# A change to a kernel

A Trainium2 kernel in Tile. Each change is traced through the code before it is run; then its result is given, and at the end why.

## The inputs

From the reference program:

~~~python
D_MODEL = 1024
BATCH = 1
SEQ = 512
DEPTH = 1
A_HEADS = 8
A_LAT = 128
A_HEAD_DIM = 64
IDX_HEADS = 8
IDX_DIM = 64
TOPK_MAX = 256
B_HEADS = 8
B_KV_HEADS = 2
B_HEAD_DIM = 64
WINDOW = 128
BLOCK = 128
N_BUCKETS = 32
MAX_DISTANCE = 128
N_BIAS_HEADS = A_HEADS + B_HEADS
N_GROUPS = 4
EXPERTS_PER_GROUP = 8
N_EXPERTS = N_GROUPS * EXPERTS_PER_GROUP
EXPERT_TOPK = 2
D_EXPERT = 256
ALPHA = (2 * DEPTH) ** 0.25
BETA = (8 * DEPTH) ** -0.25
LN_EPS = 1e-5
RMS_EPS = 1e-6
IN_WIDTHS = (A_HEADS * A_LAT, A_LAT, IDX_HEADS * IDX_DIM, IDX_DIM, IDX_HEADS,
             B_HEADS * B_HEAD_DIM, B_KV_HEADS * B_HEAD_DIM, B_KV_HEADS * B_HEAD_DIM, D_MODEL, D_MODEL)
IN_WIDTH = (A_HEADS * A_LAT + A_LAT + IDX_HEADS * IDX_DIM + IDX_DIM + IDX_HEADS
            + B_HEADS * B_HEAD_DIM + 2 * B_KV_HEADS * B_HEAD_DIM + 2 * D_MODEL)
kernel_name = "hybrid_dsa_swa_sink_hmoe_deepnorm"
_drawn_inputs = setup_inputs
def setup_inputs(seed: int = 0) -> dict:
    key = jax.random.key(seed)
    ks = jax.random.split(key, 20)
    f32 = jnp.float32
    def nrm(k, shape, scale):
        return jax.random.normal(k, shape, f32) * scale
    a_width = A_HEADS * A_HEAD_DIM
    b_width = B_HEADS * B_HEAD_DIM
    return {
        "x": nrm(ks[0], (BATCH, SEQ, D_MODEL), 1.0),
        "w_in": nrm(ks[1], (DEPTH, D_MODEL, IN_WIDTH), D_MODEL ** -0.5),
        "kv_norm_g": 1.0 + nrm(ks[2], (DEPTH, A_LAT), 0.02),
        "w_uv": nrm(ks[3], (DEPTH, A_HEADS, A_LAT, A_HEAD_DIM), A_LAT ** -0.5),
        "w_branch_a": nrm(ks[4], (DEPTH, a_width, D_MODEL), a_width ** -0.5),
        "sinks": nrm(ks[5], (DEPTH, B_HEADS), 0.5),
        "w_branch_b": nrm(ks[6], (DEPTH, b_width, D_MODEL), b_width ** -0.5),
        "w_out": nrm(ks[7], (DEPTH, D_MODEL, D_MODEL), BETA * D_MODEL ** -0.5),
        "rel_bias": nrm(ks[8], (N_BUCKETS, N_BIAS_HEADS), 0.5),
        "ln1_g": 1.0 + nrm(ks[9], (DEPTH, D_MODEL), 0.02),
        "ln1_b": nrm(ks[10], (DEPTH, D_MODEL), 0.02),
        "w_group": nrm(ks[11], (DEPTH, D_MODEL, N_GROUPS), D_MODEL ** -0.5),
        "b_group": nrm(ks[12], (DEPTH, N_GROUPS), 0.01),
        "w_router": nrm(ks[13], (DEPTH, D_MODEL, N_EXPERTS), D_MODEL ** -0.5),
        "b_router": nrm(ks[14], (DEPTH, N_EXPERTS), 0.01),
        "w_gate": nrm(ks[15], (DEPTH, N_EXPERTS, D_MODEL, D_EXPERT), D_MODEL ** -0.5),
        "w_up": nrm(ks[16], (DEPTH, N_EXPERTS, D_MODEL, D_EXPERT), D_MODEL ** -0.5),
        "w_down": nrm(ks[17], (DEPTH, N_EXPERTS, D_EXPERT, D_MODEL), BETA * D_EXPERT ** -0.5),
        "ln2_g": 1.0 + nrm(ks[18], (DEPTH, D_MODEL), 0.02),
        "ln2_b": nrm(ks[19], (DEPTH, D_MODEL), 0.02),
    }
def setup_inputs(seed=0):
    import zlib
    import numpy as np
    out = dict(_drawn_inputs(seed))
    spreads = {}
    factors = {'kv_norm_g': 8.0,
     'sinks': 161.165,
     'b_group': 18.506,
     'b_router': 23.113,
     'ln2_g': 24.559,
     'ln2_b': 24.033,
     'w_branch_b': 3.843}
    for name, (base, spread) in spreads.items():
        noise = np.random.default_rng([zlib.crc32(name.encode()), seed]).standard_normal(out[name].shape)
        drawn = base * np.exp(spread * noise) if base else spread * noise
        out[name] = __import__('jax').numpy.asarray(drawn.astype(out[name].dtype))
    for name, factor in factors.items():
        out[name] = (out[name] * factor).astype(out[name].dtype)
    return out
~~~

## The kernel

This version passes the check below. Parts that the changes do not touch are left out, as marked.

~~~python
import functools
import math
from contextlib import ExitStack
import concourse.bass as bass
import concourse.tile as tile
from concourse import mybir
from concourse.masks import make_identity
from concourse._compat import with_exitstack
F32 = mybir.dt.float32
F32R = mybir.dt.float32r
BF16 = mybir.dt.bfloat16
I32 = mybir.dt.int32
AF = mybir.ActivationFunctionType
ALU = mybir.AluOpType
AX = mybir.AxisListType
PSUM = bass.MemoryType.PSUM
DRAM = bass.MemoryType.DRAM
P = 128
D = 1024
T = 512
NB = 4
KC = 8
NE = 32
CAP = 64
NEG = -float(2.0 ** 100)
GONE = -3.0e38
ALPHA = 2.0 ** 0.25
LN_EPS = 1e-5
RMS_EPS = 1e-6
PAGES = 20
WARM = 14
OV_AT = 8
LOOP_AT = 15
PRE = [3, 6]
WO_PRE = {9: 8, 15: 16}
ORDER = ["k", "i0", "i1", "i2", "i3", "t0", "t1", "t2", "t3", "K", "b0", "g0", "b1", "g1", "b2", "g2", "b3", "g3",
         "q0", "q1", "q2", "q3", "g4", "q4", "g5", "q5", "g6", "q6", "g7", "q7"] + [f"g{i}" for i in range(8, 16)]
TILES = [n for n in ORDER if n[0] != "t"]
SWA_AT = "g3"
DSA_FILL = (1, 1)
@with_exitstack
def block_kernel(ctx: ExitStack, tc: tile.TileContext, xT, x, w_tm, w_in, w_uv, w_br, w_out, relb, oh,
                 kv_g, sinks, ln1_g, ln1_b, ln1_t, w_rt, b_rt, w_up, w_dn, ln2_g, ln2_b, out):
    nc = tc.nc
    const = ctx.enter_context(tc.tile_pool(name="const", bufs=1))
    dram = ctx.enter_context(tc.tile_pool(name="dram", bufs=1, space=DRAM))
    psum = ctx.enter_context(tc.tile_pool(name="psum", bufs=1, space=PSUM))
    small = ctx.enter_context(tc.tile_pool(name="small", bufs=4))
    pages = ctx.enter_context(tc.tile_pool(name="pages", bufs=1))
    def bank(tag, bufs):
        return psum.tile([P, 512], F32, name=tag, tag=tag, bufs=bufs)
    def mm_bank():
        return bank("mm", 2)
    def qk_bank():
        return bank("qk", 2)
    def tr_bank():
        return bank("tr", 2)
    def pv_bank():
        return bank("pv", 2)
    def page(dt, name):
        return pages.tile([P, 2048], dt, name=name, tag="pg", bufs=PAGES)
    def temp(dt, name, tag="ms"):
        return pages.tile([P, 512], dt, name=name, tag=tag, bufs={"ms": 4, "lg": 6, "pt": 6}[tag])
    def bcast(src, n):
        return bass.AP(tensor=src.tensor, offset=src.offset, ap=[[0, P], [1, n]])
    def split(raw, hi, lo):
        nc.scalar.activation(hi, raw, AF.Copy)
        nc.vector.tensor_sub(lo, raw, hi.bitcast(F32))
    def mm3(o, a, b, start, stop):
        nc.tensor.matmul(o, a[0], b[0], start=start, stop=False)
        nc.tensor.matmul(o, a[0], b[1], start=False, stop=False)
        nc.tensor.matmul(o, a[1], b[0], start=False, stop=stop)
    raws, tiles = {}, {}
    at = {"load": 0, "split": 0}
    def w_load_upto(n):
        while at["load"] < min(n, len(TILES) // 2):
            i = at["load"]
            raws[i] = page(F32, "wraw")
            if i == 0:
                nc.sync.dma_start(raws[i][:, 0:1024], w_in[i][:, 0:1024])
            else:
                nc.sync.dma_start(raws[i], w_in[i])
            at["load"] += 1
    def w_split_upto(n):
        while at["split"] < min(n, len(TILES)):
            i = at["split"]
            w_load_upto(i // 2 + 1)
            hl = page(F32R, "whl")
            split(raws[i // 2][:, (i % 2) * 1024:(i % 2 + 1) * 1024], hl[:, 0:1024], hl[:, 1024:2048])
            v = hl.rearrange("p (s k c) -> p s k c", s=2, k=KC)
            tiles[i] = (v[:, 0], v[:, 1])
            at["split"] += 1
# ... lines 93 to 118 left out
    def fill(n):
        for _ in range(n):
            done.add(next(steps, None))
    def need(name):
        while name not in done:
            fill(1)
    iot = const.tile([P, T], F32, name="iot")
    nc.gpsimd.iota(iot, pattern=[[1, T]], base=1, channel_multiplier=0, allow_small_or_imprecise_dtypes=True)
    part1 = const.tile([P, 1], F32, name="part1")
    nc.gpsimd.iota(part1, pattern=[[0, 1]], base=1, channel_multiplier=1, allow_small_or_imprecise_dtypes=True)
    before = const.tile([P, P], BF16, name="before")
    nc.vector.tensor_scalar(before, iot[:, 0:P], part1, None, op0=ALU.is_gt)
    ones = const.tile([P, P], BF16, name="ones")
    nc.vector.memset(ones, 1.0)
    rank4 = const.tile([P, 4], F32, name="rank4")
    nc.vector.tensor_scalar(rank4, iot[:, 0:4], -1.0, 5.0, op0=ALU.mult, op1=ALU.add)
    info = const.tile([P, NB, 16, 5], BF16, name="info")
# ... lines 136 to 138 left out
    ident = const.tile([P, P], F32, name="ident")
    make_identity(nc, ident)
    identr = const.tile([P, P], F32R, name="identr")
    nc.vector.tensor_copy(identr, ident)
    tri = const.tile([P, P], F32, name="tri")
    nc.gpsimd.memset(tri, 0.0)
    nc.gpsimd.affine_select(out=tri, in_=tri, pattern=[[-1, P]], compare_op=ALU.is_ge, fill=NEG, base=0,
                            channel_multiplier=1)
    warm = temp(BF16, "warm")
    nc.vector.memset(warm, 0.0)
    relx = small.tile([33, 16], F32, name="relx", bufs=1)
# ... lines 150 to 152 left out
    dra = dram.tile([8, 640], F32, name="dra")
    drb = dram.tile([8, 384], F32, name="drb")
    ska = dram.tile([8, P, 256], F32, name="ska")
    skb = dram.tile([8, P, 512], F32, name="skb")
# ... lines 157 to 178 left out
    kvg = const.tile([P, P], F32, name="kvg")
    nc.sync.dma_start(kvg, bcast(kv_g, P))
    snk = const.tile([P, 8], F32, name="snk")
    nc.sync.dma_start(snk, bcast(sinks, 8))
    tmraw = page(F32, "tmraw")
    nc.sync.dma_start(tmraw, w_tm)
    pgV = page(F32, "pgV")
    ckv = pgV[:, 0:512].rearrange("p (b c) -> p b c", b=NB)
    vb = pgV[:, 512:1024].rearrange("p (b c) -> p b c", b=NB)
    widx = const.tile([P, NB, 8], F32, name="widx")
    def stack_heads(src_ps, n, scale, h, dst):
        for s in range(2):
            t = dst[(2 * h + s) // 4][:, ((2 * h + s) % 4) * T:((2 * h + s) % 4) * T + n]
            src = src_ps[s * 64:(s + 1) * 64, :n]
            nc.scalar.activation(t[0:64], src, AF.Copy, scale=scale)
            nc.vector.scalar_tensor_tensor(t[64:128], src, scale, t[0:64].bitcast(F32), op0=ALU.mult,
                                           op1=ALU.subtract)
    def stack_keys(src, t, s):
        a, b = (slice(z * 64, (z + 1) * 64) for z in (s, 1 - s))
        nc.scalar.activation(t[a, 0], src, AF.Copy)
        nc.vector.tensor_sub(t[a, 1], src, t[a, 0].bitcast(F32))
        nc.sync.dma_start(t[b].bitcast(F32), t[a].bitcast(F32))
    pgA = page(F32R, "pgA")
    pgB = page(F32R, "pgB")
    kidx = pgA[:, 0:1024].rearrange("p (s t) -> p s t", s=2)
    ckvT = pgB[:, 0:1024].rearrange("p (s t) -> p s t", s=2)
    ckh = pgB[:, 1024:1536].rearrange("p (b c) -> p b c", b=NB)
    ckl = pgB[:, 1536:2048].rearrange("p (b c) -> p b c", b=NB)
    msk = {3: pgA[:, 1024:1536], 2: pgA[:, 1536:1920], 1: const.tile([P, 256], F32R, name="msk1")}
    wT = temp(F32, "wT")
    tmh = page(F32R, "tmh")
    tml = page(F32R, "tml")
    tmhv = tmh.rearrange("p (k c) -> p k c", k=KC)
    tmlv = tml.rearrange("p (k c) -> p k c", k=KC)
    qs = [page(F32R, "qs") for _ in range(2)]
    raw_kv = temp(F32, "rawkv", "lg")
    ms4 = small.tile([P, NB], F32, name="ms4", bufs=1)
    def post_k(_, ps):
        stack_keys(ps[0:64], kidx, 0)
        nc.scalar.activation(wT[64:72], ps[64:72], AF.Copy, scale=8.0 ** -0.5)
    def post_t(b, ps):
        nc.scalar.activation(raw_kv[:, b * P:(b + 1) * P], ps[:, 0:128], AF.Copy)
        nc.scalar.activation(vb[:, b], ps[:, 128:256], AF.Copy)
        sq = small.tile([P, P], F32, name="sq", bufs=1)
        nc.scalar.activation(sq, raw_kv[:, b * P:(b + 1) * P], AF.Square, accum_out=ms4[:, b:b + 1])
    post["k"] = post_k
    post["i"] = lambda i, ps: stack_heads(ps, 384, 1.0, i, qs)
    post["t"] = post_t
    need("k")
    for a, n, h in ((0, 512, 0), (512, 128, 0), (640, 384, 8)):
        pr = qk_bank()
        nc.tensor.matmul(pr[0:8, 0:n], relx[:, h:h + 8], ohp[0:33, a:a + n], start=True, stop=True)
        nc.vector.tensor_copy(rows[0:8, a:a + n], pr[0:8, 0:n])
    nc.gpsimd.dma_start(dra, rows[0:8, 0:640])
    nc.gpsimd.dma_start(drb, rows[0:8, 640:1024])
    need("i0")
    tp = tr_bank()
    for b in range(NB):
        nc.tensor.transpose(tp[:, b * 8:b * 8 + 8], wT[64:72, b * P:(b + 1) * P], ident[64:72, 64:72])
    nc.vector.tensor_copy(widx, tp[:, 0:32].rearrange("p (b h) -> p b h", b=NB))
    pgS = page(F32, "pgS")
    score = {1: pgS[:, 0:256], 2: pgS[:, 256:640], 3: pgS[:, 640:1152]}
    def index_score(b, h):
        n = (b + 1) * P
# ... lines 243 to 247 left out
        nc.tensor.matmul(ps[:, :n], lh, kidx[:, 1, :n], start=False, stop=True)
        rl = temp(F32, "rl")
        nc.scalar.activation(rl[:, :n], ps[:, :n], AF.Relu, scale=0.125)
        if h == 0:
# ... lines 252 to 265 left out
    def topk_steps():
        for b in range(1, NB):
            acc = score[b]
            for r in range(16):
                mx = small.tile([P, 8], F32, name="mx8")
                nc.vector.max(out=mx, in_=acc)
                yield 1
                nc.vector.match_replace(out=acc, in_to_replace=mx, in_values=acc, imm_value=GONE)
                yield 1
            nc.vector.tensor_scalar(msk[b], acc, -2.0e38, NEG, op0=ALU.is_gt, op1=ALU.mult)
            yield 1
    tk = topk_steps()
    def topk(n):
        for _ in range(n):
            next(tk, 0)
    def spread(n, row, cols, sk):
        per = 2048 // n
        t = [page(F32, "bias") for _ in range(8 // per)]
        nc.scalar.dma_start(sk, bass.AP(tensor=row.tensor, offset=row.offset + P - 1,
                                        ap=[[cols, 8], [-1, P], [1, n]]))
        for j, pg in enumerate(t):
            nc.scalar.dma_start(pg.rearrange("p (h n) -> p h n", h=per),
                                sk[j * per:(j + 1) * per].rearrange("h p n -> p h n"))
        return [t[h // per][:, (h % per) * n:(h % per + 1) * n] for h in range(8)]
    tgs = []
    def post_g(i, ps):
        if i % 4 == 0:
            tgs.append(page(F32, "tg"))
        c = (i % 4) * T
        nc.scalar.activation(tgs[i // 4][:, c:c + T], ps, AF.Tanh, scale=0.5)
    kbs = []
    def post_K(_, ps):
        pgK = page(F32R, "pgK")
        for g in range(2):
            t = pgK[:, g * 1024:(g + 1) * 1024].rearrange("p (s t) -> p s t", s=2)
            stack_keys(ps[g * 64:(g + 1) * 64], t, g)
            kbs.append(t)
    qb = []
    def post_b(i, ps):
        if i % 2 == 0:
            qb.append(page(F32R, "qb"))
        stack_heads(ps, T, 0.125, i, qb)
# ... lines 308 to 312 left out
    for b in range(NB):
        nc.vector.scalar_tensor_tensor(ckv[:, b], raw_kv[:, b * P:(b + 1) * P], ms4[:, b:b + 1], kvg, op0=ALU.mult,
                                       op1=ALU.mult)
        topk(2)
    fill(4)
    tp = tr_bank()
    for b in range(NB):
        nc.tensor.transpose(tp[:, b * P:(b + 1) * P], ckv[:, b], ident)
    nc.scalar.activation(ckvT[:, 0], tp, AF.Copy)
    nc.vector.tensor_sub(ckvT[:, 1], tp, ckvT[:, 0].bitcast(F32))
    tb_bias = spread(256, drb, 384, ska)
    while SWA_AT not in done:
        fill(1)
        topk(1)
    ybh = page(F32R, "ybh").rearrange("p (i t) -> p i t", i=4)
    ybl = page(F32R, "ybl").rearrange("p (i t) -> p i t", i=4)
    def swa_logits(b):
        n = P if b == 0 else 2 * P
        per = 512 // n
        m8 = small.tile([P, 8], F32, name="m8")
        Ls = []
        for c in range(8 // per):
            psq = qk_bank()
            L = temp(F32, "Lb", "lg")
            for ii in range(per):
                h = c * per + ii
                o = psq[:, ii * n:(ii + 1) * n]
                lh = qb[h // 4][:, (h % 4) * T + b * P:(h % 4) * T + (b + 1) * P]
                ks = slice((b + 1) * P - n, (b + 1) * P)
                nc.tensor.matmul(o, lh, kbs[h // 4][:, 0, ks], start=True, stop=False)
                nc.tensor.matmul(o, lh, kbs[h // 4][:, 1, ks], start=False, stop=True)
            for ii in range(per):
                h = c * per + ii
                Ls.append(L[:, ii * n:(ii + 1) * n])
                nc.vector.tensor_tensor_reduce(Ls[h], psq[:, ii * n:(ii + 1) * n], tb_bias[h][:, 256 - n:], 1.0,
                                               snk[:, h:h + 1], ALU.add, ALU.max, m8[:, h:h + 1])
            fill(1)
            topk(1)
        return Ls, m8
    def swa_probs(b, Ls, m8):
        s8 = small.tile([P, 8], F32, name="s8a")
        nm = small.tile([P, 8], F32, name="nm")
        nc.vector.tensor_scalar(nm, m8, -1.0, None, op0=ALU.mult)
        se = small.tile([P, 8], F32, name="se")
        nc.vector.tensor_add(se, nm, snk)
        for h in range(8):
            nc.scalar.activation(Ls[h], Ls[h], AF.Exp, bias=nm[:, h:h + 1], accum_out=s8[:, h:h + 1])
        nc.scalar.activation(se, se, AF.Exp)
        nc.vector.tensor_add(s8, s8, se)
        nc.vector.reciprocal(s8, s8)
        for h in range(8):
            nc.scalar.activation(Ls[h], Ls[h], AF.Copy, scale=s8[:, h:h + 1])
    def swa_out(b, Ls):
        n = P if b == 0 else 2 * P
        py = pv_bank()
        parts = [(s, g) for s in range(n // P) for g in range(2)]
        pts = {}
        def turn(s, g):
            tp = tr_bank()
            for i in range(4):
                nc.tensor.transpose(tp[:, i * P:(i + 1) * P], Ls[g * 4 + i][:, s * P:(s + 1) * P], ident)
            pt = temp(F32, "ptb", "pt")
            if g == 0:
                nc.scalar.activation(pt, tp, AF.Copy)
            else:
                nc.vector.tensor_copy(pt, tp)
            pts[s, g] = pt
        turn(*parts[0])
        for x in range(len(parts)):
            if x + 1 < len(parts):
                turn(*parts[x + 1])
            fill(1)
# ... lines 385 to 393 left out
    def post_q(h, o):
        if h % 2 == 0:
            ql[h // 2] = page(F32R, "ql").rearrange("p (h s t) -> p h s t", h=2, s=2)
        t = ql[h // 2][:, h % 2]
        nc.scalar.activation(t[:, 0], o, AF.Copy, scale=sc)
        nc.vector.scalar_tensor_tensor(t[:, 1], o, sc, t[:, 0].bitcast(F32), op0=ALU.mult, op1=ALU.subtract)
    post["q"] = post_q
    lg = {0: swa_logits(0)}
    swa_probs(0, *lg[0])
    for b in range(NB):
        if b + 1 < NB:
            lg[b + 1] = swa_logits(b + 1)
            swa_probs(b + 1, *lg[b + 1])
        fill(1)
        topk(2)
        swa_out(b, lg.pop(b)[0])
    topk(200)
    ta_bias = spread(512, dra, 640, skb)
    yah = page(F32R, "yah").rearrange("p (i t) -> p i t", i=4)
    yal = page(F32R, "yal").rearrange("p (i t) -> p i t", i=4)
    split(ckv, ckh, ckl)
    def dsa_logits(h):
        t = ql[h // 2][:, h % 2]
        La, Lb_, Lc = (temp(F32, "La", "lg") for _ in range(3))
        Ls = {0: La[:, 0:128], 1: La[:, 128:384], 2: Lb_[:, 0:384], 3: Lc}
        m4 = small.tile([P, 4], F32, name="ma4")
        for b in range(NB):
            n = (b + 1) * P
            c0 = P if b == 1 else 0
            if b != 1:
                psq = qk_bank()
            o = psq[:, c0:c0 + n]
            tq = slice(b * P, (b + 1) * P)
            nc.tensor.matmul(o, t[:, 0, tq], ckvT[:, 0, :n], start=True, stop=False)
            nc.tensor.matmul(o, t[:, 0, tq], ckvT[:, 1, :n], start=False, stop=False)
            if b:
                nc.tensor.matmul(o, identr, msk[b], start=False, stop=False)
            nc.tensor.matmul(o, t[:, 1, tq], ckvT[:, 0, :n], start=False, stop=True)
            nc.vector.tensor_tensor_reduce(Ls[b], o, ta_bias[h][:, T - n:], 1.0, -3.0e38, ALU.add, ALU.max,
                                           m4[:, b:b + 1])
            if b:
                fill(DSA_FILL[0])
        s4 = small.tile([P, 4], F32, name="sa4")
        nm = small.tile([P, 4], F32, name="nma")
        nc.vector.tensor_scalar(nm, m4, -1.0, None, op0=ALU.mult)
        for b in range(NB):
            nc.scalar.activation(Ls[b], Ls[b], AF.Exp, bias=nm[:, b:b + 1], accum_out=s4[:, b:b + 1])
        nc.vector.reciprocal(s4, s4)
        for b in range(NB):
            if b < 2:
                nc.vector.tensor_scalar(Ls[b], Ls[b], s4[:, b:b + 1], None, op0=ALU.mult)
            else:
                nc.scalar.activation(Ls[b], Ls[b], AF.Copy, scale=s4[:, b:b + 1])
        return Ls
    wuv = pgV[:, 1024:1536].rearrange("p (h d) -> p h d", h=8)
    nc.scalar.dma_start(wuv, w_uv.rearrange("p (h d) -> p h d", h=8))
    oTs = {}
    def dsa_out(h, Ls):
        po = pv_bank()
        grps = ((0,), (1,), (2, 3))
        pts = {}
        def turn(g):
            tp = tr_bank()
            w = 0
            for s in g:
                for b in range(s, NB):
                    nc.tensor.transpose(tp[:, w:w + P], Ls[b][:, s * P:(s + 1) * P], ident)
                    w += P
            ph, pl = temp(F32R, "ptah", "pt"), temp(F32R, "ptal", "pt")
            nc.scalar.activation(ph[:, :w], tp[:, :w], AF.Copy)
            nc.vector.tensor_sub(pl[:, :w], tp[:, :w], ph[:, :w].bitcast(F32))
            pts[g] = (ph, pl)
        turn(grps[0])
        for x in range(3):
# ... lines 468 to 472 left out
            for s in grps[x]:
                n = (NB - s) * P
                mm3(po[:, s * P:], (ckh[:, s], ckl[:, s]), (ph[:, c:c + n], pl[:, c:c + n]), s == 0, s == 3)
                c += n
        oT = temp(F32, "oT")
        nc.scalar.activation(oT, po, AF.Copy)
        oTs[h] = oT
    def dsa_up(i):
        pu = pv_bank()
        for s in range(2):
            nc.tensor.matmul(pu[s * 64:(s + 1) * 64], wuv[:, 2 * i + s], oTs[2 * i + s], start=True, stop=True)
        nc.scalar.activation(yah[:, i], pu, AF.Copy)
        nc.vector.tensor_sub(yal[:, i], pu, yah[:, i].bitcast(F32))
    need("q0")
    lg = {0: dsa_logits(0)}
    for h in range(8):
        if h + 1 < 8:
            need(f"q{h + 1}")
            lg[h + 1] = dsa_logits(h + 1)
        if h and h % 2 == 0:
            dsa_up(h // 2 - 1)
        dsa_out(h, lg.pop(h))
    fill(2)
    dsa_up(3)
# ... lines 497 to 500 left out
    def br_prep(j):
        if j < 8:
            if j % 2 == 0:
                braws[j // 2] = page(F32, "braw")
                nc.sync.dma_start(braws[j // 2], w_br[j // 2])
            bhl = page(F32R, "bhl")
            split(braws[j // 2][:, (j % 2) * 1024:(j % 2 + 1) * 1024], bhl[:, 0:1024], bhl[:, 1024:2048])
            bhls[j] = bhl.rearrange("p (z s k c) -> p z s k c", z=2, s=2, k=4)
    woraw = {}
    def wo_load(i):
        woraw[i] = page(F32, "woraw")
        nc.sync.dma_start(woraw[i], w_out[i])
    def wo_prep(i):
        hi, lo = page(F32R, "woh"), page(F32R, "wol")
        raw = woraw.pop(i)
        for z in range(2):
            c = slice(z * 1024, (z + 1) * 1024)
            split(raw[:, c], hi[:, c], lo[:, c])
        for k in range(KC):
            wo[i, k] = (hi[:, k * 256:(k + 1) * 256], lo[:, k * 256:(k + 1) * 256])
# ... lines 521 to 525 left out
    def load_pieces(n):
        for e, q in pieces[loaded["n"]:n]:
            t = page(F32, "wexp")
            if q < 2:
                nc.sync.dma_start(t, w_up[e, q])
                ups.setdefault(e, []).append(t)
            else:
                nc.sync.dma_start(t, w_dn[e])
                dns[e] = t
        loaded["n"] = max(n, loaded["n"])
    sel = const.tile([P, NB, NE], BF16, name="sel")
    wts = const.tile([P, NB, NE], F32, name="wts")
    key = const.tile([P, NB, NE], F32, name="key")
    lgt = const.tile([P, NB, 36], F32, name="lgt")
    lgm = const.tile([P, NB, NE], F32, name="lgm")
    tops = const.tile([P, 2, NB], F32, name="tops")
    wrt = const.tile([P, KC, 36], F32, name="wrt")
    nc.sync.dma_start(wrt, w_rt.rearrange("p (k c) -> p k c", k=KC))
    ln1c = const.tile([P, 2, KC], F32, name="ln1c")
    nc.sync.dma_start(ln1c, ln1_t.rearrange("p (z k) -> p z k", z=2))
    cst = const.tile([P, 2, 36], F32, name="cst")
    def route_consts():
        brt = temp(F32, "brt")[:, 0:36]
        nc.sync.dma_start(brt, bcast(b_rt, 36))
        bw = temp(F32, "bw")[:, 0:KC * 36].rearrange("p (k c) -> p k c", k=KC)
        nc.vector.tensor_tensor(bw, wrt, ln1c[:, 1, :, None].to_broadcast([P, KC, 36]), ALU.mult)
        nc.vector.tensor_tensor(wrt, wrt, ln1c[:, 0, :, None].to_broadcast([P, KC, 36]), ALU.mult)
        one = temp(F32, "one")[:, 0:P]
        nc.vector.memset(one, 1.0)
        pc = qk_bank()
        for z, w_ in enumerate((wrt, bw)):
            for k in range(KC):
                nc.tensor.matmul(pc[:, z * 36:(z + 1) * 36], one, w_[:, k], start=(k == 0), stop=(k == KC - 1))
        nc.vector.tensor_copy(cst[:, 0], pc[:, 0:36])
        nc.vector.tensor_add(cst[:, 1], pc[:, 36:72], brt)
# ... lines 561 to 601 left out
    def stats(z, st, q):
        nc.vector.bn_stats(st[:, q], z[:, q * T:(q + 1) * T])
    def deviation(st, eps):
        mv = small.tile([P, 2], F32, name="mv")
        nc.vector.bn_aggr(mv, st)
        rs = small.tile([P, 1], F32, name="rs")
        nc.vector.tensor_scalar(rs, mv[:, 1:2], eps, None, op0=ALU.add)
        nc.scalar.activation(rs, rs, AF.Sqrt)
        nc.vector.reciprocal(rs, rs)
        return mv, rs
    def normalise(z, mv, rs):
        sh = small.tile([P, 1], F32, name="sh")
        nc.vector.scalar_tensor_tensor(sh, mv[:, 0:1], -1.0, rs, op0=ALU.mult, op1=ALU.mult)
        nc.scalar.activation(z, z, AF.Identity, scale=rs, bias=sh)
    def scale_shift(z, mv, rs, g, shared=False):
        for q in range(2):
            c = slice(q * T, (q + 1) * T)
            e = nc.gpsimd if shared and q else nc.vector
            if shared:
                e.tensor_mul(z[:, c], z[:, c], g[:, c])
                e.tensor_add(z[:, c], z[:, c], g[:, D + q * T:D + (q + 1) * T])
            else:
                e.scalar_tensor_tensor(z[:, c], z[:, c], mv[:, 0:1], g[:, c], op0=ALU.subtract, op1=ALU.mult)
                e.scalar_tensor_tensor(z[:, c], z[:, c], rs, g[:, D + q * T:D + (q + 1) * T], op0=ALU.mult,
                                       op1=ALU.add)
    plg = qk_bank()[:, 0:NB * 36].rearrange("p (b c) -> p b c", b=NB)
    xts = {}
    def router_turn(b, q):
        tp = tr_bank()
        for k in range(2):
            c = (q * 2 + k) * P
            nc.tensor.transpose(tp[:, k * P:(k + 1) * P], acc[b][:, c:c + P], ident)
        xt = temp(F32, "x1T")
        nc.scalar.activation(xt[:, 0:256], tp[:, 0:256], AF.Copy)
        xts[b, q] = xt
    def router_part(b, q):
        xt = xts.pop((b, q))
        for k in range(2):
            nc.tensor.matmul(plg[:, b], xt[:, k * P:(k + 1) * P], wrt[:, q * 2 + k],
                             start=(b == 0 and q == 0 and k == 0), stop=(q == 3 and k == 1), skip_group_check=True)
    def route(b, mv, rs):
        r = small.tile([P, 4], F32, name="rr", bufs=2)
        nc.vector.tensor_scalar(r[:, 0:1], mv[:, 0:1], -1.0, None, op0=ALU.mult)
        lg = lgt[:, b]
        nc.vector.scalar_tensor_tensor(lg, cst[:, 0], r[:, 0:1], plg[:, b], op0=ALU.mult, op1=ALU.add)
        nc.vector.scalar_tensor_tensor(lg, lg, rs, cst[:, 1], op0=ALU.mult, op1=ALU.add)
        gm = tops[:, 0, b:b + 1]
        nc.vector.tensor_reduce(gm, lg[:, 0:4], axis=AX.X, op=ALU.max)
        gv = small.tile([P, 4], F32, name="gv", bufs=2)
        nc.vector.scalar_tensor_tensor(gv, lg[:, 0:4], gm, rank4, op0=ALU.is_equal, op1=ALU.mult)
        nc.vector.tensor_reduce(r[:, 1:2], gv, axis=AX.X, op=ALU.max)
        nc.vector.tensor_scalar(gv, gv, r[:, 1:2], NEG, op0=ALU.is_lt, op1=ALU.mult)
        nc.vector.tensor_tensor(lgm[:, b].rearrange("p (g e) -> p g e", g=4),
                                lg[:, 4:36].rearrange("p (g e) -> p g e", g=4),
                                gv[:, :, None].to_broadcast([P, 4, 8]), ALU.add)
        mx = small.tile([P, 16], F32, name="mx16", bufs=2)
# ... lines 658 to 660 left out
        s32 = small.tile([P, NE], F32, name="s32", bufs=2)
# ... lines 662 to 664 left out
    def queue(b):
        pp = qk_bank()
        for bb in range(b):
            nc.tensor.matmul(pp[:, 0:NE], ones, sel[:, bb], start=(bb == 0), stop=False)
        nc.tensor.matmul(pp[:, 0:NE], before, sel[:, b], start=(b == 0), stop=True)
        nc.vector.scalar_tensor_tensor(key[:, b], pp[:, 0:NE], 1.0, sel[:, b], op0=ALU.add, op1=ALU.mult)
    def route_weights():
        eg = small.tile([P, NB, 4], F32, name="eg", bufs=1)
        nc.vector.tensor_tensor(eg, lgt[:, :, 0:4], tops[:, 0, :, None].to_broadcast([P, NB, 4]), ALU.subtract)
        nc.scalar.activation(eg, eg, AF.Exp)
        nc.vector.tensor_tensor(wts, lgm, tops[:, 1, :, None].to_broadcast([P, NB, NE]), ALU.subtract)
        nc.scalar.activation(wts, wts, AF.Exp)
        r = small.tile([P, 2, NB], F32, name="wr", bufs=1)
# ... lines 678 to 681 left out
        nc.vector.reciprocal(r[:, 0], r[:, 0])
        nc.vector.tensor_tensor(wts, wts, r[:, 0, :, None].to_broadcast([P, NB, NE]), ALU.mult)
        wp = small.tile([P, NB, 16], F32, name="wp", bufs=1)
        nc.vector.tensor_add(wp, wts[:, :, 0:16], wts[:, :, 16:32])
# ... lines 686 to 689 left out
    tok = const.tile([P, 16], F32, name="tok")
    wsl = const.tile([P, 16], F32, name="wsl")
    idx = const.tile([P, 16], I32, name="idx")
    def slots(i0, i1):
        pi = qk_bank()
        for i in range(i0, i1):
            G = temp(BF16, "G")[:, 0:T].rearrange("p (b s) -> p b s", b=NB)
            kv = key.rearrange("p b (s e) -> p b s e", s=2)[:, :, :, i:i + 1]
            nc.vector.tensor_tensor(G.rearrange("p b (s c) -> p b s c", s=2),
                                    iot[:, None, None, 0:CAP].to_broadcast([P, NB, 2, CAP]),
                                    kv.to_broadcast([P, NB, 2, CAP]), ALU.is_equal)
            for b in range(NB):
                nc.tensor.matmul(pi[:, i * 8:i * 8 + 5], G[:, b], info[:, b, i], start=(b == 0), stop=(b == NB - 1))
        v = small.tile([P, 16, 8], F32, name="sl", bufs=1)
# ... lines 704 to 710 left out
    x1d = dram.tile([T, D], F32, name="x1d")
    first = {0: [pv_bank(), pv_bank()]}
    def places_of(i, b):
        G = temp(F32, "G1")[:, 0:P]
        kv = key[:, b].rearrange("p (s e) -> p s e", s=2)[:, :, i:i + 1]
        nc.vector.tensor_tensor(G.rearrange("p (s c) -> p s c", s=2), iot[:, None, 0:CAP].to_broadcast([P, 2, CAP]),
                                kv.to_broadcast([P, 2, CAP]), ALU.is_equal)
        return G
    def first_gather(i, b):
        G = places_of(i, b)
        for k in range(KC):
            nc.tensor.matmul(first[i][k // 4][:, (k % 4) * P:(k % 4 + 1) * P], acc[b][:, k * P:(k + 1) * P], G,
                             start=(b == 0 and k % 4 == 0), stop=(b == NB - 1 and k % 4 == 3), skip_group_check=True)
    sts = [small.tile([P, 2, 6], F32, name="st") for _ in range(NB)]
    def normed(b):
        mv, rs = deviation(sts[b], LN_EPS)
        route(b, mv, rs)
        normalise(acc[b], mv, rs)
        scale_shift(acc[b], mv, rs, g1, True)
        nc.gpsimd.dma_start(x1d[b * P:(b + 1) * P], acc[b])
    units = [(q, b) for q in range(2) for b in range(NB)] + [(q, b) for b in range(NB) for q in (2, 3)]
    due = {}
    def later(n, f, *args):
        due.setdefault(n, []).append((f, args))
    for n in range(len(units) + 6):
        if n < len(units):
            q, b = units[n]
            if n in (4, 6):
# ... lines 739 to 757 left out
        for f, args in due.pop(n, ()):
            f(*args)
        if n == len(units) + 2:
            first[1] = [mm_bank(), mm_bank()]
            for b in range(3):
                first_gather(1, b)
    first_gather(1, 3)
    def gather(ix, m=P):
        pg = page(F32, "xg")
        nc.gpsimd.memset(pg[:, 0:D], 0.0)
        nc.gpsimd.indirect_dma_start(out=pg[0:m, 0:D], out_offset=None, in_=x1d[:, :],
                                     in_offset=bass.IndirectOffsetOnAxis(ap=ix, axis=0),
                                     bounds_check=T - 1, oob_is_err=False)
        return pg
    def evac_x(banks, o):
        r = []
        for q in range(2):
            c = o[:, q * T:(q + 1) * T]
            nc.scalar.activation(c, banks[q], AF.Copy)
            r += [c[:, k * P:(k + 1) * P] for k in range(4)]
        return r
    def transposed(pg):
        banks = []
        for q in range(2):
            tp = tr_bank()
            for k in range(4):
                c = (q * 4 + k) * P
                nc.tensor.transpose(tp[:, k * P:(k + 1) * P], pg[:, c:c + P], ident)
            banks.append(tp)
        return evac_x(banks, pg[:, D:2 * D])
    def run(parts, n):
        for _ in range(n):
            if parts:
                parts.pop(0)()
    def up_proj(xt, up, ph=None, parts=()):
        n = len(up)
        m = n * CAP
        ph = ph or mm_bank()
        for k in range(KC):
            for s in range(n):
                nc.tensor.matmul(ph[s * 64:(s + 1) * 64], xt[k][:, s * 64:(s + 1) * 64],
                                 up[s][k // 4][:, (k % 4) * T:(k % 4 + 1) * T], start=(k == 0), stop=(k == KC - 1))
            if k >= 2:
                run(parts, 1)
        h = temp(F32, "h")
        nc.scalar.activation(h[:m, 0:256], ph[:m, 0:256], AF.Silu)
        nc.vector.tensor_mul(h[:m, 0:256], h[:m, 0:256], ph[:m, 256:512])
        return h
    def turn_hidden(h, n, parts=()):
        m = n * CAP
        tp = tr_bank()
        for f in range(2):
            nc.tensor.transpose(tp[:, f * m:(f + 1) * m], h[:m, f * P:(f + 1) * P], ident[:m, :m])
        hT = temp(F32, "hT")
        nc.scalar.activation(hT[:, 0:2 * m], tp[:, 0:2 * m], AF.Copy)
        run(parts, KC)
        return hT
    def down_half(hT, dn, hf):
        m = len(dn) * CAP
        py = pv_bank()
        for f in range(2):
            for s in range(len(dn)):
                c = f * m + s * 64
                nc.tensor.matmul(py[s * 64:(s + 1) * 64], hT[:, c:c + 64],
                                 dn[s][:, f * D + hf * T:f * D + (hf + 1) * T], start=(f == 0), stop=(f == 1))
        return py[:m]
    def down_proj(h, dn, w_, parts=()):
        m = len(dn) * CAP
        hT = turn_hidden(h, len(dn), parts)
        r = []
        for hf in range(2):
            py = down_half(hT, dn, hf)
            yh_, yl_ = temp(F32R, "yh", ("lg", "pt")[hf]), temp(F32R, "yl", ("lg", "pt")[hf])
            nc.scalar.activation(yh_[:m], py, AF.Copy, scale=w_)
            nc.vector.scalar_tensor_tensor(yl_[:m], py, w_, yh_[:m].bitcast(F32), op0=ALU.mult, op1=ALU.subtract)
            r.append((yh_[:m], yl_[:m]))
        return r
    def places(tk_, m):
        ct = temp(F32R, "ct", "pt")
        nc.vector.tensor_scalar(ct[:m], iot[:m], tk_, None, op0=ALU.is_equal)
        return ct[:m]
    def combine(ct, y):
        def part(hf, b):
            pc = qk_bank()
            for z in range(2):
                nc.tensor.matmul(pc, ct[:, b * P:(b + 1) * P], y[hf][z], start=(z == 0), stop=(z == 1))
            a = acc[b][:, hf * T:(hf + 1) * T]
            nc.vector.tensor_add(a, a, pc)
        return [functools.partial(part, hf, b) for hf in range(2) for b in range(NB)]
    cnt = const.tile([P, NE], F32, name="cnt")
    ovt = const.tile([P, NE], F32, name="ovt")
    ovi = const.tile([P, NE], F32, name="ovi")
    ovk = const.tile([P, 4, NB], F32, name="ovk")
    novi = const.tile([P, 1], I32, name="novi")
    jc = const.tile([P, 1], F32, name="jc")
    tv = const.tile([P, NB, 2], F32, name="tv")
    for b in range(NB):
        nc.vector.tensor_scalar(tv[:, b, 0:1], part1, float(b * P), None, op0=ALU.add)
    nc.vector.memset(tv[:, :, 1:2], 1.0)
    nc.vector.memset(jc, 1.0)
    def overflow_tiles():
        pn = mm_bank()
        for b in range(NB):
            nc.tensor.matmul(pn[:, 0:NE], ones, sel[:, b], start=(b == 0), stop=(b == NB - 1))
        nc.vector.tensor_copy(cnt, pn[:, 0:NE])
        nc.vector.tensor_scalar(ovt, cnt, float(CAP), None, op0=ALU.is_gt)
        for m in range(2, T // CAP):
            nc.vector.scalar_tensor_tensor(ovt, cnt, float(m * CAP), ovt, op0=ALU.is_gt, op1=ALU.add)
        with nc.allow_low_precision("small whole numbers"):
            nc.vector.tensor_reduce(novi, ovt, axis=AX.X, op=ALU.add)
        o = small.tile([P, NE], F32, name="ov", bufs=1)
        nc.vector.memset(o, 1.0)
        nc.vector.tensor_tensor_scan(ovi, o, ovt, 0.0, op0=ALU.mult, op1=ALU.add)
        nc.vector.tensor_sub(o, ovi, ovt)
        nc.vector.tensor_scalar(o, o, float(CAP), -float(CAP), op0=ALU.mult, op1=ALU.add)
        g = small.tile([P, NB, NE], F32, name="ovg", bufs=1)
        nc.vector.tensor_tensor(g, key, o[:, None, :].to_broadcast([P, NB, NE]), ALU.add)
        nc.vector.scalar_tensor_tensor(g, key, float(CAP), g, op0=ALU.is_gt, op1=ALU.mult)
        nc.vector.tensor_reduce(ovk[:, 0], g, axis=AX.X, op=ALU.max)
        nc.vector.tensor_reduce(ovk[:, 1], g, axis=AX.X, op=ALU.add)
        nc.vector.tensor_sub(ovk[:, 1], ovk[:, 1], ovk[:, 0])
        w2 = small.tile([P, NB, NE], F32, name="ovw", bufs=1)
        for z in range(2):
            nc.vector.tensor_tensor(w2, g, ovk[:, z, :, None].to_broadcast([P, NB, NE]), ALU.is_equal)
            nc.vector.tensor_mul(w2, w2, wts)
            nc.vector.tensor_reduce(ovk[:, 2 + z], w2, axis=AX.X, op=ALU.add)
    def overflow_tile(j):
        o = small.tile([P, NE], F32, name="ov", bufs=1)
        nc.vector.tensor_scalar(o, ovi, j, None, op0=ALU.is_le)
        ef = small.tile([P, 1], F32, name="ef", bufs=1)
        nc.vector.tensor_reduce(ef, o, axis=AX.X, op=ALU.add)
        ei = small.tile([P, 1], I32, name="ei", bufs=1)
        nc.vector.tensor_scalar(ei, ef, float(NE - 1), None, op0=ALU.min)
        er = nc.values_load(ei[0:1, 0:1], engines=[mybir.EngineType.SP], min_val=0, max_val=NE - 1)
        jt = small.tile([P, 1], F32, name="jt", bufs=1)
        if isinstance(j, float):
            nc.vector.memset(jt, j * CAP)
        else:
            nc.vector.tensor_scalar(jt, j, float(CAP), None, op0=ALU.mult)
        kk = small.tile([P, 2, NB], F32, name="ovkk", bufs=1)
        nc.vector.tensor_scalar(kk, ovk[:, 0:2], jt, None, op0=ALU.subtract)
        og, ow = (temp(F32, "og").rearrange("p (z b c) -> p z b c", z=2, b=NB) for _ in range(2))
        nc.vector.tensor_tensor(og, iot[:, None, None, 0:CAP].to_broadcast([P, 2, NB, CAP]),
                                kk[:, :, :, None].to_broadcast([P, 2, NB, CAP]), ALU.is_equal)
        nc.vector.tensor_tensor(ow, og, ovk[:, 2:4, :, None].to_broadcast([P, 2, NB, CAP]), ALU.mult)
        so = small.tile([P, 3], F32, name="ovs", bufs=1)
        for c, m_ in enumerate((og, ow)):
            po = mm_bank()
            for b in range(NB):
                for z in range(2):
                    nc.tensor.matmul(po[0:CAP, 0:2], m_[:, z, b], tv[:, b], start=(b == 0 and z == 0),
                                     stop=(b == NB - 1 and z == 1))
            nc.vector.tensor_copy(so[0:CAP, c:c + 1], po[0:CAP, c:c + 1])
        nc.vector.tensor_scalar(so[0:CAP, 2:3], so[0:CAP, 0:1], 0.0, 4096.0, op0=ALU.is_equal, op1=ALU.mult)
        io = small.tile([P, 1], I32, name="ovi_", bufs=1)
        nc.vector.scalar_tensor_tensor(io[0:CAP], so[0:CAP, 0:1], -1.0, so[0:CAP, 2:3], op0=ALU.add, op1=ALU.add)
        pg = gather(io[0:CAP, 0:1], CAP)
        up = [page(F32, "wup") for _ in range(2)]
        dn = page(F32, "wdn")
        for q in range(2):
            nc.sync.dma_start(up[q], w_up[bass.ds(er, 1), q].rearrange("o p n -> (o p) n"))
        nc.sync.dma_start(dn, w_dn[bass.ds(er, 1)].rearrange("o p n -> (o p) n"))
        return pg, [up], [dn], so[0:CAP, 0:1], so[0:CAP, 1:2]
    xg0 = page(F32, "xg0")
    xt = {i: evac_x(first[i], xg0[:, i * D:(i + 1) * D]) for i in range(2)}
# ... lines 923 to 927 left out
    def stage(w):
        if w == "ov":
            jobs[w] = overflow_tile(0.0)
        else:
            pg = None
            load_pieces(6 * w + 6)
            if w >= 2:
                pg = gather(idx[:, w:w + 1])
            es = (w, w + 16)
            jobs[w] = (pg, [ups[e] for e in es], [dns[e] for e in es], tok[:, w:w + 1], wsl[:, w:w + 1])
    for w in work[:2]:
        stage(w)
    slots(2, 4)
    stage(work[2])
    late = []
    for n, w in enumerate(work):
        if n % 2 == 0 and 4 + n < 16:
            slots(4 + n, 6 + n)
        if n == 2:
            overflow_tiles()
        if n + 3 < len(work):
            stage(work[n + 3])
        if n + 3 == len(work):
            g2 = page(F32, "ln2")
            nc.sync.dma_start(g2[:, 0:D], bcast(ln2_g, D))
            nc.sync.dma_start(g2[:, D:2 * D], bcast(ln2_b, D))
        if w == LOOP_AT:
            nov = nc.values_load(novi[0:1, 0:1], min_val=0, max_val=15)
            with tc.For_i(1, nov, 1):
                pg, up, dn, tk_, w_ = overflow_tile(jc)
                y = down_proj(up_proj(transposed(pg), up), dn, w_)
                run(combine(places(tk_, CAP), y), 8)
                nc.vector.tensor_scalar(jc, jc, 1.0, None, op0=ALU.add)
        pg, up, dn, tk_, w_ = jobs.pop(w)
        h = up_proj(xt.pop(w), up, None if n else pv_bank(), late)
        if n + 1 < len(work):
            ct = places(tk_, len(up) * CAP)
            if work[n + 1] not in xt:
                xt[work[n + 1]] = transposed(jobs[work[n + 1]][0])
            late = combine(ct, down_proj(h, dn, w_, late))
    run(late, 8)
    zs = page(F32, "zs")
    pz = [qk_bank() for _ in range(2)]
    for b in range(NB):
        G = places_of(15, b)
        for hf in range(2):
            nc.tensor.matmul(pz[hf], G, acc[b][:, hf * T:(hf + 1) * T], start=(b == 0), stop=(b == NB - 1))
    for hf in range(2):
        nc.scalar.activation(zs[:, hf * T:(hf + 1) * T], pz[hf], AF.Copy)
    ins = small.tile([P, 2, NB, 2], F32, name="ins", bufs=1)
    k15 = key.rearrange("p b (s e) -> p b s e", s=2)[:, :, :, 15]
    nc.vector.tensor_scalar(ins[:, 0], k15, float(CAP), None, op0=ALU.is_le)
    nc.vector.scalar_tensor_tensor(ins[:, 0], k15, 0.0, ins[:, 0], op0=ALU.is_gt, op1=ALU.mult)
    nc.vector.tensor_reduce(ins[:, 1, :, 0], ins[:, 0], axis=AX.X, op=ALU.add)
    nc.vector.tensor_scalar(ins[:, 1, :, 1], tv[:, :, 0], -1.0, None, op0=ALU.add)
    idl = small.tile([P, NB], I32, name="idl", bufs=1)
    nc.vector.scalar_tensor_tensor(idl, ins[:, 1, :, 0], 4096.0, ins[:, 1, :, 1], op0=ALU.mult, op1=ALU.add)
    def store(rows, ix):
        nc.gpsimd.indirect_dma_start(out=out[:, :], out_offset=bass.IndirectOffsetOnAxis(ap=ix, axis=0), in_=rows,
                                     in_offset=None, bounds_check=T - 1, oob_is_err=False)
    def finish(z, ix, shared):
        st = small.tile([P, 2, 6], F32, name="st")
        for q in range(2):
            stats(z, st, q)
        mv, rs = deviation(st, LN_EPS / ALPHA ** 2)
        if shared:
            normalise(z, mv, rs)
        scale_shift(z, mv, rs, g2, shared)
        store(z, ix)
    hT = turn_hidden(h, 2)
    for hf in range(2):
        z = zs[:, hf * T:(hf + 1) * T]
        nc.vector.scalar_tensor_tensor(z, down_half(hT, dn, hf), w_, z, op0=ALU.mult, op1=ALU.add)
    for b in range(NB):
        finish(acc[b], idl[:, b:b + 1], True)
    finish(zs[:, 0:D], idx[:, 15:16], False)
def _buckets(dist):
    import numpy as np
    n = np.maximum(dist, 0)
    nf = np.maximum(n, 1).astype(np.float32)
    large = 16 + (np.log(nf / np.float32(16)) / np.float32(math.log(8.0)) * np.float32(16)).astype(np.int32)
    return np.where(n < 16, n, np.minimum(large, 31))
def _layout(i):
    import numpy as np
# ... lines 1012 to 1017 left out
    def cols(a, n):
        return w[:, a:a + n]
    r["w_tm"] = c(np.concatenate([cols(1024, P), cols(2376, P)], 1).reshape(KC, P, 256)
                  .transpose(1, 0, 2)).reshape(P, KC * 256)
    at = {"i": 1152, "b": 1736, "q": 0, "K": 2248}
    def tile_cols(n):
        if n == "k":
            return np.concatenate([cols(1664, 64)] + [cols(1728, 8)] * 8, 1)
        j = int(n[1:] or 0)
        return cols(2504 + j % 2 * D + j // 2 * P, P) if n[0] == "g" else cols(at[n[0]] + j * P, P)
    tl = [tile_cols(n) for n in TILES]
    tl = np.stack(tl).reshape(17, 2, KC, P, P)
# ... lines 1030 to 1052 left out
    r["b_rt"] = c(np.concatenate([i["b_group"][0], i["b_router"][0]]))
    up = np.stack([i["w_gate"][0], i["w_up"][0]], 2).reshape(NE, 2, 4, P, 512)
    r["w_up"] = c(up.transpose(0, 1, 3, 2, 4)).reshape(NE, 2, P, 2048)
    r["w_dn"] = c(i["w_down"][0].reshape(NE, 2, P, D).transpose(0, 2, 1, 3)).reshape(NE, P, 2048)
    return r
_INS = ["xT", "x", "w_tm", "w_in", "w_uv", "w_br", "w_out", "relb", "oh", "kv_g", "sinks", "ln1_g", "ln1_b", "ln1_t",
        "w_rt", "b_rt", "w_up", "w_dn", "ln2_g", "ln2_b"]
def kernel(**inputs):
# ... lines 1061 to 1067 left out
    for name in _INS:
        a = laid[name]
        arrays[f"in_{name}_dram"] = a
        args.append(nc.dram_tensor(f"in_{name}_dram", a.shape, mybir.dt.from_np(a.dtype), kind="ExternalInput").ap())
    args.append(nc.dram_tensor("out_0_dram", (T, D), F32, kind="ExternalOutput").ap())
    with _tile.TileContext(nc) as tc:
        block_kernel(tc, *args)
    r = _run(nc, [arrays], core_ids=[0])
    return r.results[0]["out_0_dram"].reshape(1, T, D)
~~~

## The check

Each version is built for the chip and then run in the instruction-level simulator with its race detector on. The run must end, and the outputs must be finite and agree with the reference within bounds. A version can fail by a data race, a semaphore race, a deadlock, NaN or inf, wrong values, a read of memory that it has not written, or a refusal by the build. The simulator fills memory that was never written with NaN and refuses most reads of bytes that still belong to an earlier tile. Tile gives a tile its slot at its first write; tiles of one tag take their slots in the order in which the code first writes them, while other ready work may be reordered; a deadlock over slots is found when the kernel is built. The race detector takes semaphore waits and drains, with what follows from them, as order. Queue order serves between TensorE's matmuls and transposes, except in the row-tile case below; on another engine it does not order a compute instruction's write after an earlier compute instruction's read, whatever the distance. It also counts as data races, when nothing orders them, two engines on one PSUM bank and 32-partition quadrant, reads included; two matmuls from different row tiles of one tiling mode into one bank and quadrant; and two Pool instructions in which different Q7 cores both read or both write the same 16 partitions, the cores being counted from each operand's start partition. A wait on an engine's compute instruction covers its earlier compute instructions. Most reads of SBUF or PSUM bytes last written under another tensor's name are refused, padding included.

## Change 1, to the kernel above

~~~diff
--- before.py
+++ after.py
@@ -27,7 +27,7 @@
 ALPHA = 2.0 ** 0.25
 LN_EPS = 1e-5
 RMS_EPS = 1e-6
-PAGES = 20
+PAGES = 22
 WARM = 14
 OV_AT = 8
 LOOP_AT = 15
@@ -60,7 +60,7 @@
     def page(dt, name):
         return pages.tile([P, 2048], dt, name=name, tag="pg", bufs=PAGES)
     def temp(dt, name, tag="ms"):
-        return pages.tile([P, 512], dt, name=name, tag=tag, bufs={"ms": 4, "lg": 6, "pt": 6}[tag])
+        return pages.tile([P, 512], dt, name=name, tag=tag, bufs={"ms": 4, "pt": 5}[tag])
     def bcast(src, n):
         return bass.AP(tensor=src.tensor, offset=src.offset, ap=[[0, P], [1, n]])
     def split(raw, hi, lo):
@@ -204,14 +204,14 @@
     ckvT = pgB[:, 0:1024].rearrange("p (s t) -> p s t", s=2)
     ckh = pgB[:, 1024:1536].rearrange("p (b c) -> p b c", b=NB)
     ckl = pgB[:, 1536:2048].rearrange("p (b c) -> p b c", b=NB)
-    msk = {3: pgA[:, 1024:1536], 2: pgA[:, 1536:1920], 1: const.tile([P, 256], F32R, name="msk1")}
+    msk = {3: pgA[:, 1024:1536], 2: pgA[:, 1536:1920], 1: pgA[:, 0:256]}
     wT = temp(F32, "wT")
     tmh = page(F32R, "tmh")
     tml = page(F32R, "tml")
     tmhv = tmh.rearrange("p (k c) -> p k c", k=KC)
     tmlv = tml.rearrange("p (k c) -> p k c", k=KC)
     qs = [page(F32R, "qs") for _ in range(2)]
-    raw_kv = temp(F32, "rawkv", "lg")
+    raw_kv = pgV[:, 1536:2048]
     ms4 = small.tile([P, NB], F32, name="ms4", bufs=1)
     def post_k(_, ps):
         stack_keys(ps[0:64], kidx, 0)
@@ -219,7 +219,7 @@
     def post_t(b, ps):
         nc.scalar.activation(raw_kv[:, b * P:(b + 1) * P], ps[:, 0:128], AF.Copy)
         nc.scalar.activation(vb[:, b], ps[:, 128:256], AF.Copy)
-        sq = small.tile([P, P], F32, name="sq", bufs=1)
+        sq = temp(F32, "sq")[:, 0:P]
         nc.scalar.activation(sq, raw_kv[:, b * P:(b + 1) * P], AF.Square, accum_out=ms4[:, b:b + 1])
     post["k"] = post_k
     post["i"] = lambda i, ps: stack_heads(ps, 384, 1.0, i, qs)
@@ -331,9 +331,10 @@
         per = 512 // n
         m8 = small.tile([P, 8], F32, name="m8")
         Ls = []
+        pgL = page(F32, "Lb")
         for c in range(8 // per):
             psq = qk_bank()
-            L = temp(F32, "Lb", "lg")
+            L = pgL[:, c * 512:(c + 1) * 512]
             for ii in range(per):
                 h = c * per + ii
                 o = psq[:, ii * n:(ii + 1) * n]
@@ -414,8 +415,8 @@
     split(ckv, ckh, ckl)
     def dsa_logits(h):
         t = ql[h // 2][:, h % 2]
-        La, Lb_, Lc = (temp(F32, "La", "lg") for _ in range(3))
-        Ls = {0: La[:, 0:128], 1: La[:, 128:384], 2: Lb_[:, 0:384], 3: Lc}
+        pgL = page(F32, "La")
+        Ls = {0: pgL[:, 0:128], 1: pgL[:, 128:384], 2: pgL[:, 512:896], 3: pgL[:, 1024:1536]}
         m4 = small.tile([P, 4], F32, name="ma4")
         for b in range(NB):
             n = (b + 1) * P
@@ -827,7 +828,7 @@
         r = []
         for hf in range(2):
             py = down_half(hT, dn, hf)
-            yh_, yl_ = temp(F32R, "yh", ("lg", "pt")[hf]), temp(F32R, "yl", ("lg", "pt")[hf])
+            yh_, yl_ = temp(F32R, "yh", "pt"), temp(F32R, "yl", "pt")
             nc.scalar.activation(yh_[:m], py, AF.Copy, scale=w_)
             nc.vector.scalar_tensor_tensor(yl_[:m], py, w_, yh_[:m].bitcast(F32), op0=ALU.mult, op1=ALU.subtract)
             r.append((yh_[:m], yl_[:m]))
@@ -870,13 +871,12 @@
         nc.vector.tensor_tensor_scan(ovi, o, ovt, 0.0, op0=ALU.mult, op1=ALU.add)
         nc.vector.tensor_sub(o, ovi, ovt)
         nc.vector.tensor_scalar(o, o, float(CAP), -float(CAP), op0=ALU.mult, op1=ALU.add)
-        g = small.tile([P, NB, NE], F32, name="ovg", bufs=1)
+        g, w2 = (temp(F32, "ovg")[:, 0:NB * NE].rearrange("p (b e) -> p b e", b=NB) for _ in range(2))
         nc.vector.tensor_tensor(g, key, o[:, None, :].to_broadcast([P, NB, NE]), ALU.add)
         nc.vector.scalar_tensor_tensor(g, key, float(CAP), g, op0=ALU.is_gt, op1=ALU.mult)
         nc.vector.tensor_reduce(ovk[:, 0], g, axis=AX.X, op=ALU.max)
         nc.vector.tensor_reduce(ovk[:, 1], g, axis=AX.X, op=ALU.add)
         nc.vector.tensor_sub(ovk[:, 1], ovk[:, 1], ovk[:, 0])
-        w2 = small.tile([P, NB, NE], F32, name="ovw", bufs=1)
         for z in range(2):
             nc.vector.tensor_tensor(w2, g, ovk[:, z, :, None].to_broadcast([P, NB, NE]), ALU.is_equal)
             nc.vector.tensor_mul(w2, w2, wts)
@@ -961,10 +961,10 @@
         pg, up, dn, tk_, w_ = jobs.pop(w)
         h = up_proj(xt.pop(w), up, None if n else pv_bank(), late)
         if n + 1 < len(work):
-            ct = places(tk_, len(up) * CAP)
             if work[n + 1] not in xt:
                 xt[work[n + 1]] = transposed(jobs[work[n + 1]][0])
-            late = combine(ct, down_proj(h, dn, w_, late))
+            y = down_proj(h, dn, w_, late)
+            late = combine(places(tk_, len(up) * CAP), y)
     run(late, 8)
     zs = page(F32, "zs")
     pz = [qk_bank() for _ in range(2)]
~~~

### Trace

1. The diff, hunk by hunk.
 - `PAGES` goes from 20 to 22, so tag "pg" gains two 8 KiB slots.
 - Tag "lg" (6 slots of 2 KiB) disappears and "pt" goes from 6 to 5.
 - `msk[1]` moves from its own const tile onto `pgA[:, 0:256]`.
 - `raw_kv` moves to `pgV[:, 1536:2048]`.
 - `sq` moves to tag "ms".
 - `swa_logits` and `dsa_logits` each take one page, `pgL`, in place of "lg" tiles.
 - `yh_`/`yl_` of both halves use "pt".
 - `g` and `w2` in `overflow_tiles` use "ms".
 - `places` in the main loop now follows `down_proj`.

2. Does it fit? Added: 2 × 8192 = 16384 bytes per partition. Removed: "lg" 12288, one "pt" 2048, `msk1` 1024, `sq` 512, `ovg` 512, `ovw` 512, in all 16896. The total falls by 512 bytes, so space is no obstacle.

3. `msk[1]` over `kidx`. `kidx` is `pgA[:, 0:1024]`, so the mask overwrites the first 256 columns of its first half. Could an index score still want them? `msk[1]` is written at the 33rd step of `topk_steps`, a generator defined only after lines 252 to 265. The printed calls start with `topk(2)` in the `ckv` loop. The callers of `index_score` are not printed, so their order cannot be read off fully. If they precede those calls, the overlap inside one tile gives an ordinary write-after-read wait. The printed lines show no read of `kidx` after that point. The mask matmul still receives an F32R operand of 256 columns written by VectorE.

4. `raw_kv` in `pgV`. Columns 0:512 are `ckv`, 512:1024 `vb`, 1024:1536 `wuv`; 1536:2048 had no printed user. `post_t` writes each 128-column block before the `Square` and before the `ckv` multiply reads it. Input and output of that multiply are disjoint columns of one tile. No conflict there.

5. `sq` in "ms". Four slots; `wT` holds one from `post_k` until the transposes into `tp` after `need("i0")`. `sq` has one writer and no reader, so it is released at once. `g` and `w2` hold two of four inside `overflow_tiles`, with no other "ms" allocation between. Each is written before it is read.

6. `pgL` in the logits. For b = 0, per = 4 and two chunks fill columns 0:1024; for b = 1 to 3, per = 2 and four chunks fill 0:2048. In the DSA part the ranges 0:128, 128:384, 512:896 and 1024:1536 are disjoint. Readers touch only `Ls`, so the gaps are not read by the printed lines. How many are live at once? `lg[b + 1]` is made while `lg[b]` lives, and `swa_out(b)` is emitted before `swa_logits(b + 2)`: two pages, matching the two added slots. The DSA loop likewise keeps two. The exact page load with `stream` cannot be formed, since its lines are left out.

7. "pt" in the attention parts. `swa_out` turns one part ahead: two `ptb`. `dsa_out` turns a pair ahead by its printed shape: four tiles, within five; part of that loop is unseen.

8. "pt" in the expert loop, ordinary trip. `down_proj` at trip n first calls `turn_hidden(h, len(dn), parts)`. `up_proj` runs six of the eight `late` parts (k = 2 to 7) and `run(parts, KC)` the other two. Thus every reader of the old `ct` and four y tiles is emitted before the new `yh_`. The new trip then writes yh, yl, yh, yl, ct: exactly five. At n = 0 `late` is empty. A middle trip therefore goes through, and the move of `places` behind `down_proj` is what lets it.

9. The same tag on the trip with `w == LOOP_AT`. Is `late` empty there? The previous trip ended with `late = combine(places(tk_, len(up) * CAP), y)`, which only builds eight `part` functions. On the last trip, `slots`, `stage` and the `g2` load do not run them. They run in `h = up_proj(xt.pop(w), up, ..., late)`, which stands after the `For_i` block. So on entry to the block five "pt" tiles await readers: `ct` and four halves of `y`. All five slots are taken.

10. What does the block ask for? `y = down_proj(up_proj(transposed(pg), up), dn, w_)` writes four "pt" tiles, and `run(combine(places(tk_, CAP), y), 8)` writes a fifth. The demand is 5 + 5 = 10 against 5. The version before held 3 "pt" outside (`ct` and the second half's pair) and needed 3 inside: 6 of 6, while "lg" carried 2 + 2. That resolves the old count of six.

11. Can reordering free the slots? The first `yh_` of the block waits for readers of the previous `yh`, four `part(0, b)` calls emitted after the loop. Each does `nc.tensor.tensor_add`-style accumulation through VectorE into `acc[b]`, and the loop body's own combine adds into the same `acc[b]` earlier in program order.

12. A correction to step 11: the line is `nc.vector.tensor_add(a, a, pc)`. The argument stands. Those later adds depend on the loop's adds, which depend on the block's `yh_`. Even if matmuls could be lifted over the loop, only two "qk" banks exist, so at most two of the four parts could read `yh` before an add is needed. The slot is not released, and the loop waits for work that waits for the loop. `nov` does not matter, because slots are assigned when the kernel is built, whatever the trip count.

13. Weighing. Steps 2 to 8 give no certain fault; the unseen lines leave a little doubt in steps 3 and 6. Step 10 is a cycle over "pt" slots on every schedule and is met at build time, before any value is computed. The forecast is a deadlock: the build should find that the overflow loop's `yh` tile can never get a slot.

Verdict before the run: it deadlocks (chance of passing: 4 in 100).

### Result

The version deadlocked.

~~~text
DeadlockException: Deadlock detected!
Tile yh_5827 (needed by I-5724, BassTileLoopBlock from kernel.py::956) is waiting for a slot of tag 'pt' of pool 'pages' (bufs=5); all of that tag's slots are held by ct_5708, yh_5695, yh_5704, yl_5696, yl_5705.
If the tiles on a line above must be live at the same time, raise bufs= for their tag or give some of them another tag.
  line 1073, in kernel: with _tile.TileContext(nc) as tc:
~~~

## Trying a fix

Steps 9 and 10 found it: `ct_5708`, `yh_5695`, `yl_5696`, `yh_5704` and `yl_5705` are step 9's five waiting tiles, filling `bufs=5`; `yh_5827`, for loop block I-5724, is the first of step 10's five. The repair must run `late` before the block.

~~~diff
--- before.py
+++ after.py
@@ -953,4 +953,5 @@
             nc.sync.dma_start(g2[:, D:2 * D], bcast(ln2_b, D))
         if w == LOOP_AT:
+            run(late, 8)
             nov = nc.values_load(novi[0:1, 0:1], min_val=0, max_val=15)
             with tc.For_i(1, nov, 1):
~~~

All eight parts now precede the block, so its `yh`, `yl`, `yh`, `yl`, `ct` get five of five slots; `late` is then empty for the later `up_proj` and final `run`. No tile is added, and adds into `acc` only change order. The remaining risk is a second fault that the deadlock hid, chiefly `msk[1]` overwriting `kidx` before an index score in the left-out lines has read it. That seems unlikely. Chance of passing: 86 in 100.

The patched version passed the check.

The run confirms that emptying `late` before the `For_i` lets the build and the check finish; the patched version was not run on a chip. It cures the fault for the check. It gives up the interleaving of six of those eight parts with the `up_proj` matmuls on the `LOOP_AT` trip. The repair did not have to run `late` first: more "pt" slots, ten by step 10's count, would be another place to mend, if space allows. No hunk, `PAGES = 22` included, was tested alone.

## Why change 1 failed

A tile needs a free slot of its tag, and a slot held for a reader emitted after a loop block cannot serve the block when that reader depends on it. The message states the slot rule; the count and the order come from the code. Before the change, splitting the y halves between "lg" and "pt" protected these lines: deferred tiles and the block's own fitted together. `PAGES` plays no part in the "pt" count.

On a chip. The build stops while the instructions are being ordered, so no program exists and nothing reaches a chip.

The trace in hindsight. Steps 9 and 10 decided it. Step 9 is false in one detail: of the eight functions it says "They run in `h = up_proj(xt.pop(w), up, ..., late)`", but only k = 2 to 7 call `run(parts, 1)`, so six run there; on the last trip the other two run in the final `run(late, 8)`. All still follow the loop in the failing version.

Step 8 is wrong that the move of `places` behind `down_proj` lets a middle trip through: `combine` lists the four parts of half 0 first, so the six parts that `up_proj` runs already free that half's yh and yl before the old place of `places`, and `ct` would have found a slot there too. Step 11's "`nc.tensor.tensor_add`-style" was corrected in step 12.

Steps 3, 6 and 7 rested partly on left-out lines. The patched version keeps the mask over `kidx`, `raw_kv` in `pgV`, the "ms" tiles, `pgL` and the five "pt" slots, and it passed, which settles those doubts for the check.

To carry over. When tiles are moved into a tag or its slots are cut, count those whose readers are deferred past a loop block, add that tag's tiles that the block itself writes, and, if the sum exceeds `bufs`, see whether the deferred work depends on the block.
